# A change to a kernel

A Trainium2 kernel in raw Bass. Each change is traced through the code before it is run; then its result is given, and at the end why.

## The inputs

From the reference program:

~~~python
D_MODEL = 1024
BATCH = 1
SEQ = 256
DEPTH = 2
N_HEADS = 16
QK_NOPE_DIM = 64
QK_ROPE_DIM = 32
QK_DIM = QK_NOPE_DIM + QK_ROPE_DIM
V_HEAD_DIM = 64
Q_LORA_RANK = 384
KV_LORA_RANK = 256
ROPE_THETA = 10000.0
Q_BLOCK = 128
HYENA_WIDTH = 1024
HYENA_ORDER = 2
SHORT_CONV_WIDTH = 3
FILTER_EMB_DIM = 33
FILTER_HIDDEN = 64
DECAY_TARGET = 1e-2
FAST_DECAY_PCT = 0.3
SLOW_DECAY_PCT = 1.5
N_EXPERTS = 16
EC_CAPACITY_FACTOR = 2
EXPERT_FF = 1408
N_BRANCHES = 2
RMS_EPS = 1e-6
COL_Q = 0
COL_KV = COL_Q + Q_LORA_RANK
COL_KROPE = COL_KV + KV_LORA_RANK
COL_HYENA = COL_KROPE + QK_ROPE_DIM
COL_GATE = COL_HYENA + (HYENA_ORDER + 1) * HYENA_WIDTH
IN_COLS = COL_GATE + N_BRANCHES * D_MODEL
kernel_name = "hybrid_mla_hyena_ec_moe_encoder"
~~~

The reference program's inputs, by name, type and shape:

~~~text
x: float32 [1, 256, 1024]
norm1_w: float32 [2, 1024]
w_in: float32 [2, 1024, 5792]
q_a_norm_w: float32 [2, 384]
w_q_b: float32 [2, 384, 1536]
kv_a_norm_w: float32 [2, 256]
w_kv_b: float32 [2, 256, 2048]
q_norm_w: float32 [2, 96]
k_norm_w: float32 [2, 96]
short_conv_w: float32 [2, 3, 3072]
short_conv_b: float32 [2, 3072]
filt_w1: float32 [2, 33, 64]
filt_b1: float32 [2, 64]
filt_freq1: float32 [2, 64]
filt_w2: float32 [2, 64, 64]
filt_b2: float32 [2, 64]
filt_freq2: float32 [2, 64]
filt_w3: float32 [2, 64, 2048]
filt_skip: float32 [2, 2, 1024]
w_attn_branch: float32 [2, 1024, 1024]
w_hyena_branch: float32 [2, 1024, 1024]
w_out: float32 [2, 1024, 1024]
norm2_w: float32 [2, 1024]
router_w: float32 [2, 1024, 16]
expert_w_gate: float32 [2, 16, 1024, 1408]
expert_w_up: float32 [2, 16, 1024, 1408]
expert_w_down: float32 [2, 16, 1408, 1024]
~~~

## The kernel

This version passes the check below. Parts that the changes do not touch are left out, as marked.

~~~python
from contextlib import ExitStack
import concourse.bass as bass
from concourse import mybir
F32 = mybir.dt.float32
ALU = mybir.AluOpType
ACT = mybir.ActivationFunctionType
AX = mybir.AxisListType
ds = bass.ds
P = 128
D, S, DEPTH = 1024, 256, 2
SB, DB = S // P, D // P
NH, NOPE, ROPE, VD = 16, 64, 32, 64
# ... lines 13 to 17 left out
E, FF = 16, 1408
# ... lines 19 to 24 left out
NF_TILES = FF // P
# ... lines 26 to 28 left out
NF = 384
HW = 512
EPS = 1e-6
FREE = 1
X_FREE = 3
UNIT = DB * 512
NU, RING, RING_UNITS = 17, 5, 14
SLOT_AT = (0, 4096, 9984, 14080, 18176)
SLOT = DB * FF
M1AT = 8192
M2AT = M1AT + DB * LAT
IA = 6
# ... lines 41 to 47 stand in the diff
    return b // 4 % 3 * DB + b // 12 * 4 + b % 4
UNITS_IN_SLOT = [sum(unit_slot(n) == s for n in range(RING_UNITS)) for s in range(RING)]
C_ID = 0
C_COS = P
C_SIN = C_COS + SB * HALF
C_IOTA = C_SIN + SB * HALF
C_ONES = C_IOTA + P
# ... lines 55 to 63 stand in the diff
ROUND = 12582912.0
PI_BELOW = 3.1415925
# ... lines 66 to 74 left out
def build(nc, x, vecs, fvecs, qkw_in, consts_in, decay_in, w_lat, w_q_b, units_in,
          filt12, filt3, w_ga, w_gbu, w_down, out):
    with ExitStack() as ctx:
# ... lines 78 to 81 left out
        ring = sb("ring", 2 * SLOT)
        region = sb("region", 12 * 1024 + SPARE + DB * S + 3072)
        R = region[:, 0:12 * 1024]
        aT_t = region[:, 12 * 1024 + SPARE:12 * 1024 + SPARE + DB * S]
        W = region[:, 12 * 1024 + SPARE + DB * S:12 * 1024 + SPARE + DB * S + 3072]
        xt = sb("x", SB * D)
        xnT_t = sb("xnT", DB * S)
        uT_t = sb("uT", 24 * S)
        cst = sb("consts", C_N)
# ... lines 91 to 94 left out
        ps_t = ctx.enter_context(nc.psum_tensor("ps", [P, 8, 512], F32))
        def bank(b, n=512, off=0, rows=P, row0=0):
            return ps_t[row0:row0 + rows, b, off:off + n]
        ident = cst[:, C_ID:C_ID + P]
        x3 = xt[:, :].rearrange("p (b d) -> p b d", b=SB)
        xnT = xnT_t[:, :].rearrange("p (i s) -> p i s", i=DB)
        xn2 = xnT_t[:, :].rearrange("p (b d) -> p b d", b=SB)
        uT = uT_t[:, :].rearrange("p (c s) -> p c s", s=S)
        aT = aT_t[:, :].rearrange("p (i s) -> p i s", s=S)
# ... lines 104 to 107 left out
        k4 = R[:, k0:2 * k0].rearrange("p (b h c) -> p b h c", b=SB, h=NH)
        v_t = R[:, 2 * k0:2 * k0 + SB * D].rearrange("p (b c) -> p b c", b=SB)
        w3 = R[:, 8192:8192 + 2048]
        w12 = R[0:64, 10240:10432]
        h2T = R[:, 10432:10432 + P]
        h1T = R[0:64, 10688:10688 + S]
        rr = R[0:64, 10944:10944 + 768]
# ... lines 115 to 131 stand in the diff
        rpA = uT_t[:, 3072:3584].rearrange("p (h t c) -> p h t c", h=NH, t=2)
        rpB = uT_t[:, 3584:4096].rearrange("p (h t c) -> p h t c", h=NH, t=2)
# ... lines 134 to 150 left out
        ones = cst[:, C_ONES:C_ONES + 1]
# ... lines 152 to 165 left out
        hsum, hinv, hskip = small[:, 288:304], small[:, 304:320], small[:, 320:336]
        krB = uT_t[:, 2600:2664].rearrange("p (b t c) -> p b t c", b=SB, t=2)
# ... lines 168 to 175 stand in the diff
            if n >= RING_UNITS:
                return R[:, (n - RING_UNITS) * UNIT:(n - RING_UNITS + 1) * UNIT]
            a = SLOT_AT[unit_slot(n)]
            return ring[:, a:a + UNIT]
        def unit8(n):
            return unit(n).rearrange("p (i c) -> p i c", i=DB)
# ... lines 182 to 186 left out
        wgbu = ring[:, 0:GBU]
        wu = [ring[:, SLOT - A_COLS + i * FF:SLOT - A_COLS + (i + 1) * FF] for i in range(DB)]
        wd = R[:, 0:NF_TILES * D].rearrange("p (r d) -> p r d", r=NF_TILES)
        names = """one_dve consts_in dft_in vec_in fvec_in qkw_in filt_in decay_in wqb_in wgbu_in wu_tail_in out_done
        norm1_rms r_dve r2_dve xT_psum xw_dve xw_act r_psum xnT_dve lat_psum lat_rms lat_ready latT_psum latT_dve latT_act
# ... lines 192 to 199 stand in the diff
        pick_dve xs_psum xs_dve gsel_dve gselT_psum gselT_act gate_a gate_done up_done sil_act hid_dve hT_psum hT_dve
# ... lines 201 to 210 left out
        def _(sp):
            for L in range(DEPTH):
                def unit_is_used(n):
                    if n == 0:
# ... lines 215 to 224 stand in the diff
                    for t in range(SB):
                        sp.dma_start(x3[:, t], x[0, t * P:(t + 1) * P]).then_inc(x_in[t], 16)
                else:
                    sp.wait_ge(s["post_dve"], L * 4 + FREE)
                    sp.dma_start(vec[:, :], vecs[L]).then_inc(s["vec_in"], 16)
                sp.wait_ge(s["up_done"], L * E + FREE)
                for k in range(2):
                    cols = slice(DB * LAT // 2 * k, DB * LAT // 2 * (k + 1))
                    sp.dma_start(ring[:, M1AT + cols.start:M1AT + cols.stop], w_lat[L, :, cols]).then_inc(wlat_in[k], 16)
                sp.dma_start(unit(1), units_in[L, 1]).then_inc(unit_in[unit_slot(1)], 16)
                sp.dma_start(m2, w_q_b[L].rearrange("(i p) c -> p i c", p=P)).then_inc(s["wqb_in"], 16)
                sp.dma_start(unit(0), units_in[L, 0]).then_inc(unit_in[unit_slot(0)], 16)
                sp.dma_start(qkw[:, :], qkw_in[ds(L, 1), :].to_broadcast([P, 2 * QK])).then_inc(s["qkw_in"], 16)
                if L == 0:
                    sp.dma_start(cst[:, C_F:C_N], consts_in[:, C_F:C_N]).then_inc(s["dft_in"], 16)
                sp.wait_ge(s["xs_dve"], L * NG + FREE)
                sp.dma_start(fvec[:, :], fvecs[L]).then_inc(s["fvec_in"], 16)
                def load_gate_a(e):
                    sp.dma_start(wg_a[e % 2], w_ga[L * E + e]).then_inc(wga_in[e % 2], 16)
                def load_gate_b_up(e):
                    sp.dma_start(wgbu, w_gbu[L * E + e]).then_inc(s["wgbu_in"], 16)
                def load_gate_b_up_first(k):
                    cols = (slice(0, SLOT_AT[2]), slice(SLOT_AT[2], GBU))[k]
                    sp.dma_start(wgbu[:, cols], w_gbu[L * E, :, cols]).then_inc(s["wgbu_in"], 16)
                def load_gate_b_up_last(e):
                    for cols, arrived in ((slice(0, A_COLS), "wgbu_in"), (slice(A_COLS, 2 * SLOT - A_COLS), "wu_tail_in")):
                        sp.dma_start(wgbu[:, cols], w_gbu[L * E + e, :, cols]).then_inc(s[arrived], 16)
                def load_down(e):
                    sp.dma_start(R[:, 0:NF_TILES * D], w_down[L * E + e]).then_inc(wd_in[0], 16)
                def load_down_block(e, b, arrived):
                    cols = slice(CT * D * b, CT * D * b + len(TILES[b]) * D)
                    sp.dma_start(R[:, cols], w_down[L * E + e, :, cols]).then_inc(arrived, 16)
                for n in range(2, RING_UNITS):
                    if n == 3:
                        sp.wait_ge(s["q_psum"], (L + 1) * 6)
                    if n >= RING:
                        unit_is_used(n - RING)
                    sp.dma_start(unit(n), units_in[L, n]).then_inc(unit_in[unit_slot(n)], 16)
                for k, (reader, count) in enumerate((("prod_dve", 2), ("prod_dve", 4), ("yf_dve", 4))):
                    sp.wait_ge(s[reader], L * 4 + count)
                    sp.dma_start(unit(RING_UNITS + k), units_in[L, RING_UNITS + k]).then_inc(late_in[k], 16)
                unit_is_used(9)
                unit_is_used(10)
# ... lines 268 to 273 stand in the diff
                for b in range(FB):
                    unit_is_used(RING_UNITS + b)
                    load_down_block(0, b, wd_in[0])
                sp.wait_ge(s["lgT_psum"], L + 1)
                sp.wait_ge(s["norm2_rms"], L + 1)
                load_gate_a(1)
                for e in range(1, E):
                    if e < E - 1:
                        sp.wait_ge(s["gate_a"], L * E + e)
                        load_gate_a(e + 1)
                    sp.wait_ge(s["up_done"], L * E + e + FREE)
                    (load_gate_b_up if e < E - 1 else load_gate_b_up_last)(e)
                    sp.wait_ge(s["o_psum"], L * E + e + FREE)
# ... lines 287 to 291 left out
            sp.wait_ge(s["x_dve"], DEPTH * E * 4 + X_FREE)
            sp.dma_start(out.rearrange("a (b p) d -> p (a b) d", p=P), x3).then_inc(s["out_done"], 16)
            sp.wait_ge(s["out_done"], 16)
        @block.gpsimd
        def _(pool):
            for L in range(DEPTH):
# ... lines 298 to 309 left out
                pool.drain()
# ... lines 311 to 318 left out
                for it in range(4):
# ... lines 320 to 325 stand in the diff
            tp = nc.tensor.transpose
# ... lines 327 to 331 left out
            for n in ("gate_done", "up_done", "o_psum"):
                pe.sem_inc(s[n], FREE)
            for L in range(DEPTH):
# ... lines 335 to 402 left out
                for g in range(6):
# ... lines 404 to 410 left out
                    if g == 1:
                        pe.wait_ge(s["consts_in"], 16)
                        pe.wait_ge(s["sin_act"], 2 * L + 1)
                        mm(bank(7, S), w12[:, 64:64 + P], h1T, start=True, stop=True).then_inc(s["filt_psum"], 1)
                unit_arrived(L, 0)
                for g in range(8):
# ... lines 417 to 421 left out
                    for i in range(KVB):
                        m = mm(bank((3 + g % 6) % 7), latT[:, QB + i, t * P:(t + 1) * P], wkv[:, i, c * 512:(c + 1) * 512],
# ... lines 424 to 441 stand in the diff
                for _ in range(6):
# ... lines 443 to 445 left out
                for h in range(NH + 1):
# ... lines 447 to 474 left out
                    if h >= 1:
                        pe.wait_ge(s["pT_dve"], L * NH + g + 1)
                        if g % 2 == 1:
                            if g >= 3:
                                pe.wait_ge(s["oT_act"], L * (NH // 2) + g // 2)
                            for kb in range(SB):
                                for hd in (g - 1, g):
                                    m = mm(bank(7, S, rows=VD, row0=VD * (hd % 2)), v_t[:, kb, hd * VD:(hd + 1) * VD],
                                           pT_t[:, hd % 2, kb], start=kb == 0, stop=kb == SB - 1)
                            m.then_inc(s["pv_psum"], 1)
                next_gates()
                pe.wait_ge(s["conv_dve"], (L + 1) * 24)
                pe.wait_ge(s["oT_act"], (L + 1) * (NH // 2))
                def filter_time(it):
# ... lines 489 to 587 stand in the diff
                        pe.wait_ge(s["xmid_dve"], L * 4 + 2 * c + t + 1)
                        for b in (2 * c, 2 * c + 1):
                            for i in (2 * b, 2 * b + 1):
                                m = tp(bank(b, P, i % 2 * S + t * P), x3[:, t, i * P:(i + 1) * P], ident)
                            if t == 1:
                                m.then_inc(s["xn2T_psum"], 1)
                pe.wait_ge(s["merged_dve"], L * 8 + 7)
                for c in range(2):
                    n = 15 + c
                    unit_arrived(L, n)
                    for t in range(SB):
                        if c and t:
                            x_transposed(0)
                        for k in range(DB):
                            if c == 0 and t == 0 and k == DB - 1:
                                pe.wait_ge(s["merged_dve"], (L + 1) * 8)
# ... lines 604 to 702 left out
        def _(act):
            af = nc.scalar.activation
# ... lines 705 to 717 left out
            for L in range(DEPTH):
# ... lines 719 to 757 left out
                for g in range(6):
# ... lines 759 to 761 left out
                    af(q_t[:, t, c * 512:(c + 1) * 512], bank((3 + g) % 7), ACT.Copy).then_inc(s["q_act"], 1)
# ... lines 763 to 767 left out
                for t in range(SB):
                    act.wait_ge(s["kv_dve"], L * 8 + 4 * t + 2)
                    af(ksq[:, t], k4[:, t, :, 0:NOPE], ACT.Square).then_inc(s["ksq_act"], 1)
                act.dma_start(decay, decay_in).then_inc(s["decay_in"], 16)
                act.wait_ge(s["qkss_dve"], L + 1)
                af(rqk[:, :], ssqk[:, :], ACT.Sqrt, bias=eps, scale=1.0 / QK).then_inc(s["qkrms_act"], 1)
# ... lines 774 to 776 left out
                for h in range(NH + 1):
                    if h < NH:
                        act.wait_ge(s["qkT_psum"], L * NH + h + 1)
                        af(qkT[0:QK, h % 2], bank(2, rows=QK), ACT.Copy).then_inc(s["qkT_act"], 1)
# ... lines 781 to 787 left out
                    if h >= 1 and h % 2 == 0:
                        g = h - 1
                        act.wait_ge(s["pv_psum"], L * (NH // 2) + g // 2 + 1)
                        af(aT[:, g // 2], bank(7, S), ACT.Copy).then_inc(s["oT_act"], 1)
# ... lines 792 to 831 stand in the diff
                        af(W[:, t * HW:(t + 1) * HW], x3[:, t, c * HW:(c + 1) * HW], ACT.Square,
                           accum_out=(n2, n2b)[c][:, t:t + 1])
                    act.drain()
# ... lines 835 to 857 left out
                with act.Fori(0, E) as e:
                    n = L * E + e
                    act.wait_ge(s["gate_done"], n + 1 + FREE)
# ... lines 861 to 869 left out
        def _(dve):
            tt, ts, stt = nc.vector.tensor_tensor, nc.vector.tensor_scalar, nc.vector.scalar_tensor_tensor
            recip, copy, reduce = nc.vector.reciprocal, nc.vector.tensor_copy, nc.vector.tensor_reduce
# ... lines 873 to 908 left out
            for L in range(DEPTH):
# ... lines 910 to 984 left out
                for t in range(SB):
# ... lines 986 to 1001 left out
                    dve.drain()
# ... lines 1003 to 1006 left out
                for h in range(NH + 1):
                    g = h - 1
                    if h >= 1:
# ... lines 1010 to 1012 left out
                        dve.drain()
# ... lines 1014 to 1023 left out
                    if h >= 1:
                        dve.wait_ge(s["pT_psum"], L * NH + g + 1)
                        copy(W[:, 1024 + 512 * (g % 2):1536 + 512 * (g % 2)], bank(5 + g % 2)).then_inc(s["pT_dve"], 1)
                    if h < NH - 1:
                        conv(L, next(blocks))
# ... lines 1029 to 1082 stand in the diff
                        dve.wait_ge(s["y_psum"], L * 8 + 2 * it + jj + 1)
# ... lines 1084 to 1091 stand in the diff
                            m = stt(uT[:, b0 + r], uT[:, b0 + r], hinv[:, k:k + 1], uT[:, 8 * (n + 1) + b0 + r],
                                    ALU.mult, ALU.mult)
# ... lines 1094 to 1110 stand in the diff
                    c, t = k // 2, k % 2
                    dve.wait_ge(s["wout_psum"], L * 4 + k + 1)
                    xc = x3[:, t, c * 512:(c + 1) * 512]
                    tt(xc, xc, bank(4 + k), ALU.add).then_inc(s["xmid_dve"], 1)
# ... lines 1115 to 1123 left out
                copy(lgT, bank(4, S)).then_inc(s["lgT_dve"], 1)
# ... lines 1125 to 1127 left out
                dve.drain()
                tt(lmax[:, 0:2], lmax[:, 0:2], n2[:, 0:2], ALU.mult).then_inc(s["lmax_dve"], 1)
                dve.wait_ge(s["lexp_act"], L + 1)
                recip(lmax[:, 2:4], lmax[:, 2:4])
                dve.drain()
# ... lines 1133 to 1137 left out
                dve.drain()
# ... lines 1139 to 1151 left out
                with dve.Fori(0, NG) as g:
# ... lines 1153 to 1164 left out
                    for q in range(GROUP):
# ... lines 1166 to 1171 left out
                        dve.wait_ge(s["sil_act"], n + 1 + FREE)
                        dve.wait_ge(s["up_done"], n + 1 + FREE)
                        tt(hid_e[:, 0:2 * P], sil[:, 0:2 * P], bank(3, 2 * P), ALU.mult)
                        tt(hid_e[0:ROWS_LAST, 2 * P:FT], sil[0:ROWS_LAST, 2 * P:FT],
                           bank(3, P, 2 * P, rows=ROWS_LAST), ALU.mult).then_inc(s["hid_dve"], 1)
                        dve.wait_ge(s["hT_psum"], n + 1)
                        copy(hT[:, 0:2 * P + ROWS_LAST], bank(5, 2 * P + ROWS_LAST)).then_inc(s["hT_dve"], 1)
                        dve.wait_ge(s["o_psum"], n + 1 + FREE)
                        copy(o_sb[:, 512:1024], bank(1)).then_inc(s["o_dve"], 1)
                        for k in range(4):
                            t, c = k // 2, k % 2
                            dve.wait_ge(s["y2_psum"], n * 4 + k + 1)
                            xc = x3[:, t, c * 512:(c + 1) * 512]
# ... lines 1185 to 1201 stand in the diff
    for at, tab in ((C_COS, np.cos(ang)), (C_SIN, np.sin(ang))):
        c[:, at:at + SB * HALF] = tab.reshape(SB, P, HALF).transpose(1, 0, 2).reshape(P, -1)
    c[:, C_IOTA:C_IOTA + P] = np.arange(P)[None] % CAP + 1
    c[:, C_ONES] = 1.0
    pos = np.arange(S, dtype=f32)
    tm = pos / f32(S)
# ... lines 1208 to 1221 stand in the diff
    import numpy as np
    from concourse.bass_utils import run_bass_kernel_spmd
    a = {k: np.asarray(v) for k, v in inputs.items()}
    def cols(v):
        return v.reshape(DEPTH, -1, P).transpose(0, 2, 1)
# ... lines 1227 to 1240 left out
    w_in = k_major(a["w_in"])
    kv0, rope0, hy0 = QR, QR + KVR, QR + KVR + ROPE
    gate0 = hy0 + 3 * D
    w_lat = np.concatenate([w_in[..., 0:QR], w_in[..., rope0:hy0], w_in[..., kv0:rope0]], 3).reshape(DEPTH, P, -1)
    w_kv = k_major(a["w_kv_b"]).reshape(DEPTH, P, KVB, NH, 2, NOPE).transpose(0, 1, 2, 4, 3, 5)
    units = [w_kv.reshape(DEPTH, P, UNIT)]
    def half(w, c0):
        return w[..., c0:c0 + HW].reshape(DEPTH, P, UNIT)
    w_a, w_h, w_o = k_major(a["w_attn_branch"]), k_major(a["w_hyena_branch"]), k_major(a["w_out"])
# ... lines 1250 to 1256 stand in the diff
    filt12[:, :, 64:128] = a["filt_w2"]
    consts, decay = constants()
    w_gate, w_up = (k_major_experts(a[w], range(DB)) for w in ("expert_w_gate", "expert_w_up"))
    feed = {
        "x_in": a["x"], "vecs": vecs, "fvecs": fvecs, "qkw": qkw, "consts": consts, "decay": decay,
        "w_lat": w_lat, "w_q_b": a["w_q_b"], "units": np.stack(units, 1), "filt12": filt12,
# ... lines 1263 to 1268 left out
    for name, v in feed.items():
        v = np.ascontiguousarray(v)
        arrays[name + "_dram"] = v
        args.append(nc.dram_tensor(name + "_dram", v.shape, mybir.dt.from_np(v.dtype), kind="ExternalInput").ap())
    args.append(nc.dram_tensor("out_dram", (1, S, D), F32, kind="ExternalOutput").ap())
# ... lines 1274 to 1276 left out
~~~

## The check

Each version is built for the chip and then run in the instruction-level simulator with its race detector on. The run must end, and the outputs must be finite and agree with the reference within bounds. A version can fail by a data race, a semaphore race, a deadlock, NaN or inf, wrong values, a read of memory that it has not written, or a refusal by the build. The simulator fills memory that was never written with NaN and refuses most reads of bytes that still belong to an earlier tile.

## Change 1, to the kernel above

~~~diff
--- before.py
+++ after.py
@@ -41,7 +41,7 @@
 UP_TAIL = IA - (DB - IA)
 A_COLS = IA * FF
 GBU = 2 * SLOT - A_COLS
-SPARE = NF_TILES * D + A_COLS - 12 * 1024 - DB * S - 3072 + 256
+SPARE = NF_TILES * D + A_COLS - 12 * 1024 - DB * S - 3072 + 1280
 def unit_slot(n):
     return (n + 4) % RING
 def uT_block(b):
@@ -55,9 +55,10 @@
 C_EPS = C_ONES + 1
 C_SUM = C_EPS + 1
 C_F = C_SUM + E
-C_IF = C_F + SB * NF
-C_FEAT = C_IF + 3 * S
+C_IF = C_F + NF
+C_FEAT = C_IF + 4 * P
 C_N = C_FEAT + S
+NK = NF // 4
 KSC = QR + KVR
 TWO_PI = 6.283185307179586
 TWO_PI_PARTS = (6.28125, 0.0019350051879882812, 3.0199159795074593e-07)
@@ -115,17 +116,16 @@
         habs = R[:, 10688:11712]
         spec = R[:, 0:8192].rearrange("p (n b c) -> p n b c", n=2, b=4)
         z_t = R[:, 8192:10240].rearrange("p (h b c) -> p h b c", h=2, b=SB)
-        prod = R[:, 10240:12288].rearrange("p (k c) -> p k c", k=4)
+        ab = R[0:NK, 10240:12288].rearrange("p (k c) -> p k c", k=4)
         lat = W[:, 0:SB * LAT].rearrange("p (b c) -> p b c", b=SB)
         latT = W[:, SB * LAT:SB * LAT + 5 * S].rearrange("p (i s) -> p i s", s=S)
         p_t = W[:, 0:1024].rearrange("p (t b k) -> p t b k", t=2, b=SB)
         pT_t = W[:, 1024:2048].rearrange("p (t b k) -> p t b k", t=2, b=SB)
         qkT = W[:, 2048:3072].rearrange("p (t c) -> p t c", t=2)
         decay = region[:, 12 * 1024:12 * 1024 + 2048].rearrange("p (b c) -> p b c", b=SB)
-        hflt = W[:, 2048:3072].rearrange("p (b c) -> p b c", b=SB)
-        yT_t = W[:, 0:1536].rearrange("p (b c) -> p b c", b=3)
-        prod2 = W[:, 1536:3072].rearrange("p (b c) -> p b c", b=3)
-        sg = W[:, 0:1024].rearrange("p (t c) -> p t c", t=2)
+        hflt = W[:, 0:2048].rearrange("p (h b c) -> p h b c", h=2, b=SB)
+        terms = W[0:NK, 0:2048].rearrange("p (k c) -> p k c", k=4)
+        yf = region[0:NK, 12 * 1024:12 * 1024 + 2048].rearrange("p (k c) -> p k c", k=4)
         gm_t = W[:, 1024:2048].rearrange("p (t c) -> p t c", t=2)
         qsq = uT_t[:, 3072:6144].rearrange("p (b h c) -> p b h c", b=SB, h=NH)
         ksq = aT_t[:, :].rearrange("p (b h c) -> p b h c", b=SB, h=NH)
@@ -168,8 +168,9 @@
         qsq_rows = uT_t[:, 3072:6144].rearrange("p (r c) -> p r c", c=QK)
         ksq_rows = aT_t[:, :].rearrange("p (r c) -> p r c", c=NOPE)
         pos_flat = uT_t[:, 5440:5440 + SB * E]
-        sg_early = [ring[:, M1AT + i * 512:M1AT + (i + 1) * 512] for i in range(3)]
-        sg_early.append(region[:, 12 * 1024 + 2048:12 * 1024 + 2560])
+        sg = [ring[:, M1AT + i * 512:M1AT + (i + 1) * 512] for i in range(3)]
+        sg += [region[:, 12 * 1024 + 2048 + i * 512:12 * 1024 + 2560 + i * 512] for i in range(3)]
+        sg += [W[:, 2048 + i * 512:2560 + i * 512] for i in range(2)]
         m1 = ring[:, M1AT:M2AT].rearrange("p (i c) -> p i c", i=DB)
         m2 = ring[:, M2AT:M2AT + QB * NH * QK].rearrange("p (i c) -> p i c", i=QB)
         def unit(n):
@@ -192,8 +193,8 @@
         filt_psum arg_dve sin_act q_psum q_act kv_psum kv_dve ksq_act qkss_dve qkrms_act qw_pool kw_pool rqk_dve qkr_pool qkw_scaled qk_ready
         proj_psum conv_act conv_dve
         qkT_psum qkT_act score_psum max_dve exp_act p_dve pT_psum pT_dve pv_psum oT_act
-        f3_psum h_dve habs_act habs_pool dft_psum hsum_psum spec_dve swap_act
-        zT_psum z_act zf_psum prod_dve shift_act yf_dve y_psum post_dve
+        f3_psum h_dve habs_act habs_pool dft_psum hsum_psum hodd_act spec_dve
+        zT_psum z_act zf_psum odd_act ab_dve b_dve b_pool prod_dve yf_dve y_psum post_dve
         gate_psum branch_psum sig_act merged_dve
         wout_psum xmid_dve norm2_rms xn2_act xn2T_psum xn2T_dve xn2T_act lgT_psum lgT_dve lg_psum lmax_dve lexp_act
         aff_dve affT_psum pos_dve pos_psum
@@ -215,10 +216,10 @@
                         sp.wait_ge(s["kv_psum"], (L + 1) * 8)
                     elif n < 7:
                         sp.wait_ge(s["proj_psum"], L * 24 + 4 * n)
-                    elif n < 15 and (n - 7) % 4 < 2:
-                        sp.wait_ge(s["gate_psum"], L * 8 + (4 if n < 11 else 8))
+                    elif n < 11:
+                        sp.wait_ge(s["gate_psum"], L * 8 + (4 if n < 9 else 8))
                     elif n < 15:
-                        sp.wait_ge(s["branch_psum"], L * 8 + (4 if n < 11 else 8))
+                        sp.wait_ge(s["branch_psum"], L * 8 + (4 if n < 13 else 8))
                     else:
                         sp.wait_ge(s["wout_psum"], L * 4 + 2 * (n - 14))
                 if L == 0:
@@ -268,6 +269,7 @@
                 load_gate_a(0)
                 unit_is_used(11)
                 unit_is_used(12)
+                sp.wait_ge(s["merged_dve"], L * 8 + 3)
                 load_gate_b_up_first(0)
                 unit_is_used(13)
                 load_gate_b_up_first(1)
@@ -320,6 +322,14 @@
                     pool.wait_ge(s["habs_act"], L * 4 + it + 1)
                     nc.gpsimd.tensor_tensor(habs[:, 0:HW], habs[:, 0:HW], habs[:, HW:2 * HW],
                                             ALU.add).then_inc(s["habs_pool"], 1)
+                for it in range(4):
+                    n, c = it // 2, it % 2
+                    hb = [spec[0:NK, n, 2 + f, c * HW:(c + 1) * HW] for f in range(2)]
+                    for f in range(2):
+                        pool.wait_ge(s["b_dve"], L * 8 + 2 * it + f + 1)
+                        nc.gpsimd.tensor_tensor(terms[:, 2 + f], ab[:, 2 + f], hb[f], ALU.mult)
+                        m = nc.gpsimd.tensor_tensor(ab[:, 2 + f], ab[:, 2 + f], hb[1 - f], ALU.mult)
+                    m.then_inc(s["b_pool"], 1)
         @block.tensor
         def _(pe):
             mm = nc.tensor.matmul
@@ -424,18 +434,18 @@
                                start=i == 0, stop=i == KVB - 1)
                     m.then_inc(s["kv_psum"], 1)
                 pe.wait_ge(s["kv_dve"], (L + 1) * 8)
-                gates = iter([(i, g) for i in range(4) for g in range(2)])
+                gates = iter([(i, g) for i in range(DB) for g in range(2)])
                 def next_gates():
                     i, g = next(gates)
-                    if i == 0:
-                        n = 7 + g
+                    if i % 4 == 0:
+                        n = 7 + 2 * (i // 4) + g
                         unit_arrived(L, n)
-                    elif i >= 2 and g == 0:
+                    if i >= 2 and g == 0:
                         pe.wait_ge(s["sig_act"], L * 8 + i)
                     gate_product(i, g, bank(7 if i else 2, S, g * S))
                 def gate_product(i, g, dst):
                     for k in range(DB):
-                        m = mm(dst, unit8(7 + 4 * (i // 4) + g)[:, k, i % 4 * P:(i % 4 + 1) * P], xnT[:, k],
+                        m = mm(dst, unit8(7 + 2 * (i // 4) + g)[:, k, i % 4 * P:(i % 4 + 1) * P], xnT[:, k],
                                start=k == 0, stop=k == DB - 1)
                     if g == 1:
                         m.then_inc(s["gate_psum"], 1)
@@ -489,99 +499,111 @@
                     n, c = it // 2, it % 2
                     if it == 0:
                         pe.wait_ge(s["sin_act"], 2 * L + 2)
-                    if it == 1:
-                        pe.wait_ge(s["sig_act"], L * 8 + 1)
-                    if it >= 2:
-                        pe.wait_ge(s["h_dve"], L * 4 + it - 1)
+                    else:
+                        pe.wait_ge(s["h_dve"], L * 4 + it)
                     for t in range(SB):
                         k = slice(64 * t, 64 * (t + 1))
-                        m = mm(bank(2 * (it % 2) + t), h2T[k], w3[k, n * D + c * HW:n * D + (c + 1) * HW],
-                               start=True, stop=True)
+                        m = mm(bank(t), h2T[k], w3[k, n * D + c * HW:n * D + (c + 1) * HW], start=True, stop=True)
                     m.then_inc(s["f3_psum"], 1)
+                def basis(par, f):
+                    a = C_F + (2 * par + f) * NK
+                    return cst[:, a:a + NK]
+                def filter_spectrum(it):
+                    pe.wait_ge(s["h_dve"], L * 4 + it + 1)
+                    for f in range(2):
+                        if it >= 1:
+                            pe.wait_ge(s["spec_dve"], L * 12 + 3 * (it - 1) + f + 1)
+                        for par in range(2):
+                            m = mm(bank(3 + 2 * f + par, rows=NK), basis(par, f), hflt[:, it % 2, par], start=True, stop=True)
+                        m.then_inc(s["dft_psum"], 1)
+                def filter_sum(it):
+                    pe.wait_ge(s["habs_pool"], L * 4 + it + 1)
+                    if it == 0:
+                        pe.wait_ge(s["sig_act"], L * 8 + 1)
+                    else:
+                        pe.wait_ge(s["spec_dve"], L * 12 + 3 * it)
+                    for j in range(4):
+                        m = mm(bank(2, 1, j), habs[:, j * P:(j + 1) * P], ones, start=True, stop=True)
+                    m.then_inc(s["hsum_psum"], 1)
                 def z_transposed(it):
                     n, c = it // 2, it % 2
-                    if it >= 2:
-                        pe.wait_ge(s["post_dve"], L * 4 + it - 1 + FREE)
+                    if it == 0:
+                        pe.wait_ge(s["h_dve"], (L + 1) * 4)
                     if it >= 1:
                         pe.wait_ge(s["z_act"], L * 4 + it)
-                    for t in range(SB):
+                    if it >= 2:
+                        pe.wait_ge(s["ab_dve"], L * 4 + it)
+                        pe.wait_ge(s["post_dve"], L * 4 + it - 1 + FREE)
+                    for par in range(2):
                         for j in range(4):
-                            m = tp(bank(t, P, j * P), uT[:, 4 * c + j, t * P:(t + 1) * P], ident)
+                            m = tp(bank(par, P, j * P), uT[:, 4 * c + j, par::2], ident)
                     m.then_inc(s["zT_psum"], 1)
+                def to_spectrum(it):
+                    n, c = it // 2, it % 2
+                    pe.wait_ge(s["z_act"], L * 4 + max(it + 1, 2))
+                    if it == 0:
+                        pe.wait_ge(s["spec_dve"], (L + 1) * 12)
+                    else:
+                        pe.wait_ge(s["ab_dve"], L * 4 + it)
+                    for f in range(2):
+                        for par in range(2):
+                            m = mm(bank(2 * f + par, rows=NK), basis(par, f), z_t[:, c, par], start=True, stop=True)
+                        m.then_inc(s["zf_psum"], 1)
+                def from_spectrum(it):
+                    pe.wait_ge(s["yf_dve"], L * 4 + it + 1)
+                    if it >= 1:
+                        pe.wait_ge(s["post_dve"], L * 4 + it - 1 + FREE + 1)
+                    for j in range(4):
+                        for par in range(2):
+                            for f in range(2):
+                                a = C_IF + (2 * par + f) * P
+                                m = mm(bank(5 + j // 2, P, (j % 2) * S + par * P), yf[:, 2 * par + f, j * P:(j + 1) * P],
+                                       cst[0:NK, a:a + P], start=f == 0, stop=f == 1)
+                        if j % 2:
+                            m.then_inc(s["y_psum"], 1)
+                def more_gates(count):
+                    for _ in range(count):
+                        next_gates()
                 filter_time(0)
                 for it in range(4):
                     if it < 3:
                         filter_time(it + 1)
-                    pe.wait_ge(s["h_dve"], L * 4 + it + 1)
-                    if it >= 1:
-                        banks_read = L * 16 + 4 * (it - 1)
-                    for k, f in enumerate((2, 0, 1)):
-                        if it >= 1:
-                            pe.wait_ge(s["spec_dve"], banks_read + k + 1)
-                        for t in range(SB):
-                            m = mm(bank(5 + f), cst[:, C_F + t * NF + f * P:C_F + t * NF + (f + 1) * P],
-                                   hflt[:, t], start=t == 0, stop=t == SB - 1)
-                        m.then_inc(s["dft_psum"], 1)
-                    if it == 3:
+                    filter_spectrum(it)
+                    if it < 3:
+                        more_gates(1)
+                    else:
                         z_transposed(0)
-                    pe.wait_ge(s["habs_pool"], L * 4 + it + 1)
-                    if it >= 1:
-                        pe.wait_ge(s["spec_dve"], banks_read + 4)
-                    for j in range(4):
-                        m = mm(bank(4, 1, j), habs[:, j * P:(j + 1) * P], ones, start=True, stop=True)
-                    m.then_inc(s["hsum_psum"], 1)
-                def to_spectrum(it):
-                    if it >= 1:
-                        z_transposed(it)
-                    n, c = it // 2, it % 2
-                    if it >= 1:
-                        next_gates()
-                    pe.wait_ge(s["z_act"], L * 4 + it + 1)
-                    if it >= 1:
-                        pe.wait_ge(s["prod_dve"], L * 4 + it)
-                    for f in range(3):
-                        if it == 0 and f == 2:
-                            pe.wait_ge(s["spec_dve"], (L + 1) * 16)
-                        for t in range(SB):
-                            m = mm(bank(2 + f), cst[:, C_F + t * NF + f * P:C_F + t * NF + (f + 1) * P],
-                                   z_t[:, c, t], start=t == 0, stop=t == SB - 1)
-                        m.then_inc(s["zf_psum"], 1)
-                def from_spectrum(it):
-                    pe.wait_ge(s["yf_dve"], L * 4 + it + 1)
-                    if it >= 1:
-                        pe.wait_ge(s["post_dve"], L * 4 + it + FREE)
-                    for j in range(4):
-                        for f in range(3):
-                            m = mm(bank(5 + j // 2, S, (j % 2) * S), yT_t[:, f, j * P:(j + 1) * P],
-                                   cst[:, C_IF + f * S:C_IF + (f + 1) * S], start=f == 0, stop=f == 2)
-                        if j % 2:
-                            m.then_inc(s["y_psum"], 1)
+                    filter_sum(it)
+                z_transposed(1)
+                more_gates(1)
                 to_spectrum(0)
-                for it in range(4):
-                    if it < 3:
-                        to_spectrum(it + 1)
-                    from_spectrum(it)
-                    if it < 3:
-                        next_gates()
+                more_gates(2)
+                to_spectrum(1)
+                from_spectrum(0)
+                more_gates(3)
+                z_transposed(2)
+                from_spectrum(1)
+                to_spectrum(2)
+                more_gates(1)
+                z_transposed(3)
+                to_spectrum(3)
+                more_gates(1)
+                from_spectrum(2)
+                more_gates(3)
+                from_spectrum(3)
                 for i in range(DB):
                     c, j = i // 4, i % 4
-                    for g in range(0 if i >= 4 else 2, 4):
-                        n = 7 + 4 * c + g
+                    for g in range(2):
+                        n = 11 + 2 * c + g
                         if j == 0:
                             unit_arrived(L, n)
-                        if g == 0 and i >= 6:
-                            pe.wait_ge(s["sig_act"], L * 8 + i - 1)
-                        if g == 2 and i >= 2:
+                        if g == 0 and i >= 2:
                             pe.wait_ge(s["merged_dve"], L * 8 + i - 1)
-                        if g == 3 and i == 0:
+                        if g == 1 and i == 0:
                             pe.wait_ge(s["post_dve"], (L + 1) * 4 + FREE)
-                        dst = bank(2 * (i % 2) + g // 2, S, (g % 2) * S)
-                        if g < 2:
-                            gate_product(i, g, dst)
-                            continue
                         for k in range(DB):
-                            m = mm(dst, unit8(n)[:, k, j * P:(j + 1) * P], (aT if g == 2 else uT)[:, k],
-                                   start=k == 0, stop=k == DB - 1)
+                            m = mm(bank(2 * (i % 2) + 1, S, g * S), unit8(n)[:, k, j * P:(j + 1) * P],
+                                   (uT if g else aT)[:, k], start=k == 0, stop=k == DB - 1)
                     m.then_inc(s["branch_psum"], 1)
                 def x_transposed(c):
                     for t in range(SB):
@@ -792,40 +814,52 @@
                 def sigmoids(i, dst, b):
                     act.wait_ge(s["gate_psum"], L * 8 + i + 1)
                     af(dst, bank(b), ACT.Sigmoid).then_inc(s["sig_act"], 1)
-                sigmoids(0, sg_early[0], 2)
+                sigmoids(0, sg[0], 2)
                 def abs_h(it):
                     act.wait_ge(s["h_dve"], L * 4 + it + 1)
                     if it >= 1:
                         act.wait_ge(s["hsum_psum"], L * 4 + it)
-                    af(habs, W[:, 2048:3072], ACT.Abs).then_inc(s["habs_act"], 1)
-                abs_h(0)
-                for it in range(4):
-                    n, c = it // 2, it % 2
-                    if it < 3:
-                        abs_h(it + 1)
-                    act.wait_ge(s["spec_dve"], L * 16 + 4 * it + 1)
-                    cs = slice(c * HW, (c + 1) * HW)
-                    af(spec[0:64, n, 3, cs], spec[64:128, n, 2, cs], ACT.Copy)
-                    af(spec[64:128, n, 3, cs], spec[0:64, n, 2, cs], ACT.Copy).then_inc(s["swap_act"], 1)
+                    af(habs, W[:, 1024 * (it % 2):1024 * (it % 2 + 1)], ACT.Abs).then_inc(s["habs_act"], 1)
                 def z_out(it):
                     act.wait_ge(s["zT_psum"], L * 4 + it + 1)
-                    for t in range(SB):
-                        m = af(z_t[:, it % 2, t], bank(t), ACT.Copy)
+                    for par in range(2):
+                        m = af(z_t[:, it % 2, par], bank(par), ACT.Copy)
                     m.then_inc(s["z_act"], 1)
+                def odd_filter(it):
+                    n, c = it // 2, it % 2
+                    for f in range(2):
+                        act.wait_ge(s["dft_psum"], L * 8 + 2 * it + f + 1)
+                        af(spec[0:NK, n, 2 + f, c * HW:(c + 1) * HW], bank(4 + 2 * f, rows=NK),
+                           ACT.Copy).then_inc(s["hodd_act"], 1)
+                def odd_z(it):
+                    if it >= 1:
+                        act.wait_ge(s["prod_dve"], L * 4 + it)
+                    for f in range(2):
+                        act.wait_ge(s["zf_psum"], L * 8 + 2 * it + f + 1)
+                        af(ab[:, 2 + f], bank(2 * f + 1, rows=NK), ACT.Copy).then_inc(s["odd_act"], 1)
+                abs_h(0)
+                odd_filter(0)
+                abs_h(1)
+                odd_filter(1)
+                sigmoids(1, sg[1], 7)
+                abs_h(2)
+                odd_filter(2)
+                abs_h(3)
+                odd_filter(3)
                 z_out(0)
                 z_out(1)
-                for it in range(4):
-                    if it >= 2:
-                        z_out(it)
-                    act.wait_ge(s["prod_dve"], L * 4 + it + 1)
-                    af(prod2[0:64, 2], prod2[64:128, 0], ACT.Copy)
-                    af(prod2[64:128, 2], prod2[0:64, 1], ACT.Copy).then_inc(s["shift_act"], 1)
-                    if it >= 1:
-                        sigmoids(it, sg_early[it], 7)
-                for i in range(4, DB):
-                    if i >= 6:
-                        act.wait_ge(s["merged_dve"], L * 8 + i - 1)
-                    sigmoids(i, sg[:, i % 2], 2 * (i % 2))
+                sigmoids(2, sg[2], 7)
+                odd_z(0)
+                sigmoids(3, sg[3], 7)
+                odd_z(1)
+                sigmoids(4, sg[4], 7)
+                z_out(2)
+                odd_z(2)
+                sigmoids(5, sg[5], 7)
+                z_out(3)
+                odd_z(3)
+                for i in range(6, DB):
+                    sigmoids(i, sg[i], 7)
                 def squares(c):
                     act.wait_ge(s["xmid_dve"], L * 4 + 2 * c + 2)
                     for t in range(SB):
@@ -1029,54 +1063,61 @@
                 def decayed(it):
                     if it == 0:
                         dve.wait_ge(s["decay_in"], 16 * (L + 1))
-                    else:
-                        dve.wait_ge(s["dft_psum"], L * 12 + 3 * it)
-                        dve.wait_ge(s["habs_act"], L * 4 + it)
+                    if it >= 2:
+                        dve.wait_ge(s["dft_psum"], L * 8 + 2 * (it - 1))
+                        dve.wait_ge(s["habs_act"], L * 4 + it - 1)
                     dve.wait_ge(s["f3_psum"], L * 4 + it + 1)
                     c = it % 2
                     for t in range(SB):
-                        m = tt(hflt[:, t], bank(2 * (it % 2) + t), decay[:, t, c * HW:(c + 1) * HW], ALU.mult)
+                        m = tt(hflt[:, it % 2, t], bank(t), decay[:, t, c * HW:(c + 1) * HW], ALU.mult)
                     m.then_inc(s["h_dve"], 1)
                 decayed(0)
                 for it in range(4):
                     n, c = it // 2, it % 2
                     cs = slice(c * HW, (c + 1) * HW)
-                    for k, f in enumerate((2, 0, 1)):
-                        if k == 2 and it < 3:
-                            decayed(it + 1)
-                        dve.wait_ge(s["dft_psum"], L * 12 + 3 * it + k + 1)
-                        copy(spec[:, n, f, cs], bank(5 + f)).then_inc(s["spec_dve"], 1)
+                    if it < 3:
+                        decayed(it + 1)
+                    for f in range(2):
+                        dve.wait_ge(s["hodd_act"], L * 8 + 2 * it + f + 1)
+                        even, odd = bank(3 + 2 * f, rows=NK), spec[0:NK, n, 2 + f, cs]
+                        tt(spec[0:NK, n, f, cs], even, odd, ALU.add)
+                        tt(odd, even, odd, ALU.subtract).then_inc(s["spec_dve"], 1)
                     dve.wait_ge(s["hsum_psum"], L * 4 + it + 1)
                     k = n * DB + 4 * c
-                    copy(hsum[:, k:k + 4], bank(4, 4)).then_inc(s["spec_dve"], 1)
+                    copy(hsum[:, k:k + 4], bank(2, 4)).then_inc(s["spec_dve"], 1)
                     dve.drain()
                     recip(hinv[:, k:k + 4], hsum[:, k:k + 4])
                     tt(hskip[:, k:k + 4], hsum[:, k:k + 4], vec[:, V_SKIP + k:V_SKIP + k + 4], ALU.mult)
                     dve.drain()
                 def products(it):
                     n, c = it // 2, it % 2
-                    cs = slice(c * HW, (c + 1) * HW)
+                    ha = [spec[0:NK, n, f, c * HW:(c + 1) * HW] for f in range(2)]
                     dve.drain()
-                    dve.wait_ge(s["zf_psum"], L * 12 + 3 * it + 1)
-                    dve.wait_ge(s["swap_act"], L * 4 + it + 1)
-                    sp_ = [spec[:, n, f, cs] for f in range(4)]
-                    tt(prod[:, 0], bank(2), sp_[0], ALU.mult)
-                    tt(prod[:, 2], bank(2), sp_[1], ALU.mult)
-                    dve.wait_ge(s["zf_psum"], L * 12 + 3 * it + 2)
-                    tt(prod[:, 1], bank(3), sp_[1], ALU.mult)
-                    tt(prod[:, 3], bank(3), sp_[0], ALU.mult)
-                    dve.wait_ge(s["zf_psum"], L * 12 + 3 * it + 3)
-                    tt(prod2[:, 0], bank(4), sp_[2], ALU.mult)
-                    tt(prod2[:, 1], bank(4), sp_[3], ALU.mult).then_inc(s["prod_dve"], 1)
+                    for f in range(2):
+                        dve.wait_ge(s["odd_act"], L * 8 + 2 * it + f + 1)
+                        even, odd = bank(2 * f, rows=NK), ab[:, 2 + f]
+                        m = tt(ab[:, f], even, odd, ALU.add)
+                        if f == 1:
+                            m.then_inc(s["ab_dve"], 1)
+                        tt(odd, even, odd, ALU.subtract).then_inc(s["b_dve"], 1)
+                    dve.drain()
+                    for f in range(2):
+                        tt(terms[:, f], ab[:, f], ha[f], ALU.mult)
+                        tt(ab[:, f], ab[:, f], ha[1 - f], ALU.mult)
+                    dve.drain()
+                    tt(terms[:, 0], terms[:, 0], terms[:, 1], ALU.subtract)
+                    tt(terms[:, 1], ab[:, 0], ab[:, 1], ALU.add)
+                    dve.wait_ge(s["b_pool"], L * 4 + it + 1)
+                    tt(terms[:, 2], terms[:, 2], terms[:, 3], ALU.subtract)
+                    tt(terms[:, 3], ab[:, 2], ab[:, 3], ALU.add).then_inc(s["prod_dve"], 1)
                 def spectrum(it):
                     dve.drain()
                     if it >= 1:
                         dve.wait_ge(s["y_psum"], L * 8 + 2 * it)
-                    tt(yT_t[:, 0], prod[:, 0], prod[:, 1], ALU.subtract)
-                    tt(yT_t[:, 1], prod[:, 2], prod[:, 3], ALU.add)
-                    dve.wait_ge(s["shift_act"], L * 4 + it + 1)
-                    tt(yT_t[0:64, 2], prod2[0:64, 0], prod2[0:64, 2], ALU.subtract)
-                    tt(yT_t[64:128, 2], prod2[64:128, 1], prod2[64:128, 2], ALU.add).then_inc(s["yf_dve"], 1)
+                    for par, op in enumerate((ALU.add, ALU.subtract)):
+                        tt(yf[:, 2 * par], terms[:, 0], terms[:, 2], op)
+                        m = tt(yf[:, 2 * par + 1], terms[:, 1], terms[:, 3], op)
+                    m.then_inc(s["yf_dve"], 1)
                 def gate_z(it):
                     n, c = it // 2, it % 2
                     for jj in range(2):
@@ -1084,8 +1125,9 @@
                         b0 = 4 * c + 2 * jj
                         for r in range(2):
                             k = n * DB + b0 + r
-                            stt(uT[:, b0 + r], uT[:, b0 + r], hskip[:, k:k + 1], bank(5 + jj, S, r * S),
-                                ALU.mult, ALU.add)
+                            in_time = uT[:, b0 + r].rearrange("p (m two) -> p m two", two=2)
+                            stt(in_time, in_time, hskip[:, k:k + 1],
+                                bank(5 + jj, S, r * S).rearrange("p (two m) -> p m two", two=2), ALU.mult, ALU.add)
                         dve.drain()
                         for r in range(2):
                             k = n * DB + b0 + r
@@ -1094,17 +1136,21 @@
                     m.then_inc(s["post_dve"], 1)
                 products(0)
                 spectrum(0)
-                for it in range(4):
-                    if it < 3:
-                        products(it + 1)
-                    gate_z(it)
-                    if it < 3:
-                        spectrum(it + 1)
+                products(1)
+                gate_z(0)
+                spectrum(1)
+                gate_z(1)
+                products(2)
+                spectrum(2)
+                products(3)
+                gate_z(2)
+                spectrum(3)
+                gate_z(3)
                 for i in range(DB):
                     dve.wait_ge(s["sig_act"], L * 8 + i + 1)
                     dve.wait_ge(s["branch_psum"], L * 8 + i + 1)
                     gm = gm_t[:, i % 2]
-                    tt(gm, sg[:, i % 2] if i >= 4 else sg_early[i], bank(2 * (i % 2) + 1), ALU.mult)
+                    tt(gm, sg[i], bank(2 * (i % 2) + 1), ALU.mult)
                     dve.drain()
                     tt(mT[:, i], gm[:, 0:S], gm[:, S:2 * S], ALU.add).then_inc(s["merged_dve"], 1)
                 for k in range(4):
@@ -1185,17 +1231,19 @@
                             tt(xc, xc, bank(6 + k % 2), ALU.add).then_inc(s["x_dve"], 1)
 def constants():
     import numpy as np
-    k = np.arange(NF // 2)[:, None]
-    th = np.pi * (2 * k + 1) / NF
-    f = th * np.arange(S)[None, :]
-    g = th * (np.arange(S)[None, :] + S // 2)
-    cf, sf, ci, si = np.cos(f), -np.sin(f), 2 / NF * np.cos(g), -2 / NF * np.sin(g)
-    fwd = np.concatenate([cf[:P], sf[:P], cf[P:], sf[P:]])
-    inv = np.concatenate([ci[:P], si[:P], ci[P:], si[P:]])
+    th = np.pi * (2 * np.arange(NK)[:, None] + 1) / NF
+    t = np.arange(S)[None, :]
+    half_order = np.concatenate([np.arange(0, S, 2), np.arange(1, S, 2)])
+    fwd = np.concatenate([np.cos(th * t), -np.sin(th * t)])
+    g = th * (t + S // 2)
+    ci, si = 2 / NF * np.cos(g), -2 / NF * np.sin(g)
     c = np.zeros((P, C_N), np.float32)
     c[:, C_ID:C_ID + P] = np.eye(P)
-    c[:, C_F:C_F + SB * NF] = fwd.T.reshape(SB, P, NF).transpose(1, 0, 2).reshape(P, -1)
-    c[:, C_IF:C_IF + 3 * S] = inv.reshape(3, P, S).transpose(1, 0, 2).reshape(P, -1)
+    for par in range(2):
+        c[:, C_F + 2 * NK * par:C_F + 2 * NK * (par + 1)] = fwd.T[par::2]
+        for f, basis in enumerate((ci, si)):
+            at = C_IF + (2 * par + f) * P
+            c[0:NK, at:at + P] = basis[:, par::2]
     f32 = np.float32
     inv_freq = f32(10000.0) ** (-np.arange(0, ROPE, 2, dtype=f32) / f32(ROPE))
     ang = (np.arange(S, dtype=f32)[:, None] * inv_freq[None]).astype(f32)
@@ -1208,14 +1256,14 @@
     bands = 16
     w = f32(2.0 * np.pi) * tm[:, None] * np.linspace(1e-4, bands - 1, bands, dtype=f32)[None]
     feats = np.concatenate([tm[:, None], np.cos(w), np.sin(w)], -1)
-    c[0:33, C_FEAT:C_FEAT + S] = feats.T
+    c[0:33, C_FEAT:C_FEAT + S] = feats.T[:, half_order]
     c[:, C_EPS] = EPS
     c[:, C_SUM:C_SUM + E] = np.arange(P)[:, None] % EP == np.arange(E)[None]
     tau = np.abs(pos - S // 2) / f32(S // 2)
     low, high = np.log(1e-2) / 1.5, np.log(1e-2) / 0.3
     delta = np.abs(np.linspace(low, high, D, dtype=f32))
     decay = np.exp(-tau[:, None] * delta[None]).astype(f32)
-    decay = np.ascontiguousarray(decay.reshape(SB, P, D).transpose(1, 0, 2))
+    decay = np.ascontiguousarray(decay[half_order].reshape(SB, P, D).transpose(1, 0, 2))
     return c, decay
 def kernel(**inputs):
     import concourse.bacc as bacc
@@ -1250,7 +1298,9 @@
     for c in range(2):
         units += [half(w_in, hy0 + p * D + c * HW) for p in range(3)]
     for c in range(2):
-        units += [half(w_in, gate0 + c * HW), half(w_in, gate0 + D + c * HW), half(w_a, c * HW), half(w_h, c * HW)]
+        units += [half(w_in, gate0 + c * HW), half(w_in, gate0 + D + c * HW)]
+    for c in range(2):
+        units += [half(w_a, c * HW), half(w_h, c * HW)]
     units += [half(w_o, 0), half(w_o, HW)]
     filt12 = np.zeros((DEPTH, 64, 192), np.float32)
     filt12[:, 0:33, 0:64] = a["filt_w1"]
~~~

### Trace

1. The diff, hunk by hunk.
- Constants: `SPARE` grows by 1024 floats; `C_IF`/`C_FEAT` move; `NK = 96`.
- Views: `ab` (R 10240:12288, rows 0:96), `hflt` (W 0:2048), `terms` (W 0:2048), `yf` (on `decay`), eight `sg` slices in ring, region and W.
- Semaphores added: `hodd_act`, `odd_act`, `ab_dve`, `b_dve`, `b_pool`. Removed: `swap_act`, `shift_act`.
- SP: `unit_is_used` renumbered; one `merged_dve` wait added.
- Pool: products of the odd part. PE: new gates order, basis, spectra in banks 0..6, branches in banks 1 and 3.
- ACT: `odd_filter`, `odd_z`, sigmoids from bank 7. DVE: `decayed`, `products`, `spectrum`, `gate_z` rewritten.
- Host: half-order features and decay, 96-row bases, unit order.

2. Is the split transform right? Frequency `pi - th` gives cos times (-1)^t and the conjugate sine sign, so even+odd is A and even-odd is conj(B). `terms` 0,1 hold Re and Im of A; 2,3 those of the conjugate product. Output parity takes A+B for even t and A-B for odd t, which is `enumerate((ALU.add, ALU.subtract))`. `fwd.T[par::2]` is [128,192] at `C_F + 2*NK*par`, matching `basis`; `basis[:, par::2]` is [96,128]. `feats.T[:, half_order]` and `decay[half_order]` agree with `hflt[:, it%2, par]`. The arithmetic is sound.

3. Space. C_F=338, C_IF=722, C_FEAT=1234, C_N=1490, 640 fewer than before; region is 20992, 1024 more. Net growth is 384 floats, 1536 bytes. Ring 22528, region 20992, x 2048, xnT 2048, uT 6144 and consts 1490 come to 55250 floats, 221000 bytes, against 229376. The sizes of `small`, `vec` and others are left out, so the total cannot be formed. `sg[5]` ends at region 15872, where `aT` now starts (12288+3584), so nothing printed overlaps.

4. Units. Gates use n=7..10, branches 11..14, and the host appends them in that order. Slots: 7→1, 8→2, 9→3, 10→4, 11→0, 12→1, 13→2. Loading 12 waits for unit 7 (`gate_psum` 4), and 13 for unit 8. `load_gate_b_up_first(0)` covers ring 0:9984, including `sg[0..2]` at 8192..9728; `merged_dve` L*8+3 closes it. Late unit 14 lands on spec n=0 after `prod_dve` 2, and that increment follows the `b_pool` wait, so Pool's reads are done too.

5. Gate count. If two calls come before the filter (one call's place is left out, but the old count of 8 minus 6 gives 2), the rest are 3+1+2+3+1+1+3 = 14, so 16 = DB*2. Bank 7 reuse: gate i waits `sig_act` i, hence sigmoid i-1 has read it. Closed.

6. Filter phase. Could `decayed(1)` overwrite `pT_t` (W 1024:2048) under a PV matmul? It waits `f3_psum` 2, and the Trainium skill's TensorE page says matmuls complete in program order; PV is earlier. `decayed(2)` reuses `hflt[:,0]` after `dft_psum` 2 and `habs_act` 1. Banks 3..6: `filter_spectrum(it)` waits `spec_dve` 3(it-1)+f+1, carried by the subtract, the last reader of `even`. Banks 0,1 are freed by `h_dve`, bank 2 by the third `spec_dve`. Closed.

7. z phase memory. `z_t` overlays `w3`; `z_transposed(0)` waits `h_dve` (L+1)*4, so all `filter_time` matmuls are done. `ab` overlays `habs` and `h2T`; `to_spectrum(0)` waits `spec_dve` 12, which follows `hsum_psum` 4. `yf` overlays `decay` after the last `decayed`. `odd_z(it)` rewrites `ab[2+f]` only after `prod_dve` it. Pool writes `terms[2+f]` after `b_dve`, which follows `spectrum(it-1)` in DVE order.

8. z phase banks. `to_spectrum` writes `bank(2*f + par)`: f=0 fills 0,1 and f=1 fills 2,3. In `products`, for each f: `m = tt(ab[:, f], even, odd, ALU.add)`, then `if f == 1: m.then_inc(s["ab_dve"], 1)`, then `tt(odd, even, odd, ALU.subtract).then_inc(s["b_dve"], 1)`. Here `even` is `bank(2*f)`, bank 2 for f=1. So `ab_dve` rises when the add ends, while the subtract has still to read bank 2. Does any PE wait cover the subtract?

9. First overwrite: PE runs `to_spectrum(0)`, `more_gates(2)`, `to_spectrum(1)`. The last waits `z_act` L*4+2 and `ab_dve` L*4+1, nothing else. `more_gates(2)` waits `sig_act` 3, from `sigmoids(2)` on ACT, which precedes `odd_z(0)` and carries no DVE progress of `products`. `b_dve` is waited on only by Pool. `from_spectrum(0)`, whose `yf_dve` wait would cover it, comes after `to_spectrum(1)`. So the matmul into bank 2 rows 0:96 with f=1 is unordered with DVE's subtract reading bank 2 rows 0:96.

10. Could the f=0 matmuls space it out? Two matmuls into banks 0 and 1 come first, and may delay the bank 2 write past the subtract in time. That is timing, not an edge. The Trainium skill's PSUM page asks for semaphore guarding by bank and quadrant, and TensorE write against VectorE read there is a collision. Bank 0 is safe, because its subtract precedes the f=1 add on DVE's queue; banks 1 and 3 are read by ACT before the add.

11. Later trips. `to_spectrum(2)` follows `from_spectrum(1)`, which waits `yf_dve` 2: covered. `to_spectrum(3)` waits `z_act` 4 and `ab_dve` 3. `z_out(3)` follows `odd_z(2)` and has no wait on DVE's subtract; `from_spectrum(2)` is later. The same gap opens again. `z_transposed(2)` and `(3)` touch only banks 0,1, so `ab_dve` suffices.

12. Deadlock check. ACT after `odd_z(1)` runs `sigmoids(4)`, needing `gate_psum` 5; PE has issued 11 gates by `z_transposed(2)`, of which (5,0) waits `sig_act` 5, met once `to_spectrum(1)` has run and `prod_dve` is 1. `sigmoids(5)` needs (5,1), issued before `z_transposed(3)`. `from_spectrum(1)` waits post 1, given by `gate_z(0)`, which waits `y_psum` from `from_spectrum(0)`. No cycle.

13. Tail. Branch i=0 into bank 1 follows `from_spectrum(3)`, so `odd_act` is covered; i>=2 waits `merged_dve` i-1. W_out into bank 7 is after `merged_dve` 8, hence after `sigmoids(7)`. Closed.

14. Weighing. The split arithmetic, units and ring reuse hold, and no cycle shows. The one fault is `ab_dve` attached to the add rather than to the last reader of bank 2; it is met first at `to_spectrum(1)` of layer 0, and no printed wait closes it. The values could survive by timing, but a race detector working on order should report PE's write to bank 2 against DVE's read. The forecast is a data race.

Verdict before the run: it fails with a data race (chance of passing: 10 in 100).

### Result

The version failed with a data race.

~~~text
PsumBankConflict: PSUM bank conflict (core 0): PE WRITE(ps) and the earlier DVE READ(ps) both use PSUM bank 2, partitions 0-31, and nothing orders them: the earlier instruction is DVE instruction #244 and engine PE is only synchronized with DVE instructions through #243.
Prior Instruction I-5985 : DVE TensorTensor out=[dt.float32@region_set+11776:[[20992, 96], [1, 512]]] in=[dt.float32@ps_set+1024:[[4096, 96], [1, 512]], dt.float32@region_set+11776:[[20992, 96], [1, 512]]] op=AluOpType.subtract  update:S[b_dve]++1
Current Instruction I-1250 :  PE Matmult out=[dt.float32@ps_set+1024:[[4096, 96], [1, 512]]] in=[dt.float32@region_set+9216:[[20992, 128], [1, 512]], dt.float32@consts_set+434:[[1490, 128], [1, 96]]] start_tensor_calc=True stop_tensor_calc=True tile_size=(128, 128) tile_position=(0, 0) 
~~~

## Trying a fix

Steps 8 and 9 found this: DVE #244 is the f=1 subtract with `b_dve`, #243 the add carrying `ab_dve`, and PE's matmul is `to_spectrum`'s write to bank 2. Waiting for `b_dve` at 2*it covers both; step 11's `to_spectrum(3)` shares the line.

~~~diff
--- before.py
+++ after.py
@@ -545,5 +545,5 @@
                         pe.wait_ge(s["spec_dve"], (L + 1) * 12)
                     else:
-                        pe.wait_ge(s["ab_dve"], L * 4 + it)
+                        pe.wait_ge(s["b_dve"], L * 8 + 2 * it)
                     for f in range(2):
                         for par in range(2):
~~~

Each `products` raises `b_dve` twice, so L*8 + 2*it is reached by the last subtract of it-1, the last reader of bank 2. That subtract needs nothing from the waiting PE code, so no cycle arises, and later increments follow on DVE's own queue. `z_transposed` may keep `ab_dve`, as it touches banks 0 and 1 only. The remaining risk is a second fault, in left-out lines or in Pool's work, hidden so far. Chance of passing: 82 in 100.

The patched version failed with a data race.

~~~text
RaceCondition: Single-core race (core 0)
WRITE(region) without proper synchronization with prior op READ(region) which is DVE instruction #249, but this WRITE is only synchronized with DVE instructions through #248.
Prior Instruction I-5992 : DVE TensorTensor out=[dt.float32@region_set+17920:[[20992, 96], [1, 512]]] in=[dt.float32@region_set+17920:[[20992, 96], [1, 512]], dt.float32@region_set+18432:[[20992, 96], [1, 512]]] op=AluOpType.subtract 
Current Instruction I-5993 : DVE TensorTensor out=[dt.float32@region_set+18432:[[20992, 96], [1, 512]]] in=[dt.float32@region_set+10240:[[20992, 96], [1, 512]], dt.float32@region_set+10752:[[20992, 96], [1, 512]]] op=AluOpType.add 
~~~

### A second try, on top of the first

The bank 2 message is gone, so the first cause held; a second fault that it hid now shows. `W` starts at region 17920, so `terms[:, 0]` is at 17920 and `terms[:, 1]` at 18432. DVE #249 is the subtract into `terms[:, 0]`, reading `terms[:, 1]`. The current instruction adds `ab[:, 0]` (10240) and `ab[:, 1]` (10752) into `terms[:, 1]`. The last `dve.drain()` covers DVE only through #248, so the overwrite is not ordered after #249's read. The change added both lines. The pair for `terms[:, 2]` and `terms[:, 3]` repeats the slip. A repair can complete each subtract before the add that overwrites its second input. Running both subtracts, then one drain, then both adds orders both pairs; the final add keeps `prod_dve`, so its waiters still follow every read of `ab`.

~~~diff
--- before.py
+++ after.py
@@ -1107,7 +1107,8 @@
                     dve.drain()
                     tt(terms[:, 0], terms[:, 0], terms[:, 1], ALU.subtract)
-                    tt(terms[:, 1], ab[:, 0], ab[:, 1], ALU.add)
                     dve.wait_ge(s["b_pool"], L * 4 + it + 1)
                     tt(terms[:, 2], terms[:, 2], terms[:, 3], ALU.subtract)
+                    dve.drain()
+                    tt(terms[:, 1], ab[:, 0], ab[:, 1], ALU.add)
                     tt(terms[:, 3], ab[:, 2], ab[:, 3], ALU.add).then_inc(s["prod_dve"], 1)
                 def spectrum(it):
~~~

Both adds now start after a drain that follows both subtracts, and each add still reads finished products. Pool's work needs only `b_dve`, so moving the `b_pool` wait up adds no cycle. No count, buffer or value changes. Left to fear is a third fault: this stop came before the first `spectrum` and the first `gate_z`, so Pool's in-place products, the strided view of `uT` and the later gate order have not all been checked. Chance of passing: 77 in 100.

The patched version passed the check.

The run confirms that no reported conflict remains; the patched version was not run on a chip. The patch cures both faults. In exchange `to_spectrum` waits for one more DVE instruction, and the add into `terms[:, 1]` now also waits for `b_pool`. No run tested the drain between the `terms[:, 2]` and `terms[:, 3]` pair alone. `ab_dve` stays in `z_transposed`, where banks 0 and 1 need no later increment.

## Why change 1 failed

The deciding rule, that PE and VectorE accesses to one bank and quadrant need an ordering semaphore, comes from the Trainium skill's PSUM page and the first message. Before the change `to_spectrum` waited for `prod_dve`, which rose with the last product, itself the last VectorE read of the spectrum banks. The change put an earlier increment in its place.

The second fault has its own rule, which comes from the second message: a VectorE instruction overwrites bytes that an earlier one reads and that it does not read itself, and no drain or wait stands between them. The check does accept the in-place `tt(odd, even, odd, ALU.subtract)` and `tt(ab[:, f], ab[:, f], ha[1 - f], ALU.mult)`, which overwrite an input of the instruction in front of them without a drain; each reads the bytes that it overwrites. Before the change the products went to `prod` and `prod2`, and `spectrum` put the sums and differences into `yT_t`, so no result overwrote an input of the instruction in front of it.

The PSUM page says that an overlap of accesses raises `PSUM_COLLISION` and gives the reader mostly wrong data. On a chip only the two f=0 matmuls separate the accesses to bank 2, so harm is possible; not run.

The trace in hindsight. The forecast of a data race was right. Steps 8 and 9 decided it.

Step 14's "The one fault is `ab_dve`" is false: the reuse of `terms` inside `products` is a second one, and the trace never set the subtract into `terms[:, 0]` against the add into `terms[:, 1]`. The first fault hid it. Step 11's second gap at `to_spectrum(3)` is the same fault as the first; the patched version closes it with `b_dve` at L*8+6. Its note that `z_transposed` needs only banks 0 and 1 holds.

Step 3 could not form the total: its partial 221000 bytes lies under 229376 but above the roughly 208 KiB (212992) that the Trainium skill's SBUF page calls usable. The build accepted the kernel, which settles that doubt here. One of step 5's two earlier gate calls rested on left-out lines. The patched version supports the arithmetic of step 2 and the absence of a cycle in step 12.

To carry over. When a change splits a PSUM consumer into several instructions, check that what the bank's next writer waits for covers the last instruction that reads the bank, not just the one that first produces a result. Where a result goes into a buffer that an earlier instruction reads and its own instruction does not, check also that a drain or a wait orders the write after that read.
